# A change to a kernel

A Trainium2 kernel in Tile for eight cores. Each change is traced through the code before it is run; then its result is given, and at the end why.

## The inputs

From the reference program:

~~~python
D_MODEL = 1024
BATCH = 1
SEQ = 512
DEPTH = 2
A_HEADS = 4
A_HEAD_DIM = 256
A_WIDTH = A_HEADS * A_HEAD_DIM
A_CHUNK = 64
CONV_WIDTH = 4
B_GROUPS = 4
B_GROUP_DIM = 256
B_WIDTH = B_GROUPS * B_GROUP_DIM
POOL_WINDOWS = (2, 4, 8, 16)
C_HEADS = 16
C_HEAD_DIM = 64
C_WIDTH = C_HEADS * C_HEAD_DIM
KV_RANK = 256
IDX_HEADS = 4
IDX_DIM = 64
TOP_K_MAX = 256
Q_BLOCK = 128
NUM_BUCKETS = 32
MAX_DISTANCE = 128
EPS = 1e-6
N_EVEN = (DEPTH + 1) // 2
N_ODD = DEPTH // 2
EVEN_SPLITS = (A_WIDTH, A_WIDTH, A_WIDTH, A_WIDTH, A_WIDTH, 2 * A_HEADS, B_WIDTH, B_WIDTH)
EVEN_IN = sum(EVEN_SPLITS)
ODD_SPLITS = (C_WIDTH, KV_RANK, IDX_HEADS * IDX_DIM, IDX_DIM, IDX_HEADS, C_WIDTH)
ODD_IN = sum(ODD_SPLITS)
kernel_name = 'hybrid_mlstm_pool_dsa_gated'
_drawn_inputs = setup_float32
def setup_float32(seed: int = 0) -> dict:
    key = jax.random.key(0)
    ks = jax.random.split(key, 20)
    nrm = jax.random.normal
    f32 = jnp.float32
    b_i = 0.1 * nrm(ks[4], (N_EVEN, A_HEADS), f32)
    b_f = jnp.linspace(3.0, 6.0, A_HEADS, dtype=f32)[None] + 0.1 * nrm(ks[5], (N_EVEN, A_HEADS), f32)
    return {
        'x': nrm(ks[0], (BATCH, SEQ, D_MODEL), f32),
        'e_norm': 1.0 + 0.02 * nrm(ks[1], (N_EVEN, D_MODEL), f32),
        'e_w_in': nrm(ks[2], (N_EVEN, D_MODEL, EVEN_IN), f32) * D_MODEL ** -0.5,
        'e_conv': nrm(ks[3], (N_EVEN, CONV_WIDTH, 2 * A_WIDTH), f32) * CONV_WIDTH ** -0.5,
        'e_b_if': jnp.concatenate([b_i, b_f], axis=-1),
        'e_g_head': 1.0 + 0.02 * nrm(ks[6], (N_EVEN, A_HEADS, A_HEAD_DIM), f32),
        'e_w_pool': nrm(ks[7], (N_EVEN, B_GROUPS, B_GROUP_DIM, B_GROUP_DIM), f32) * B_GROUP_DIM ** -0.5,
        'e_s_pool': 1.0 + 0.02 * nrm(ks[8], (N_EVEN, B_WIDTH), f32),
        'e_w_out': nrm(ks[9], (N_EVEN, A_WIDTH + B_WIDTH, D_MODEL), f32) * (A_WIDTH + B_WIDTH) ** -0.5,
        'o_norm': 1.0 + 0.02 * nrm(ks[10], (N_ODD, D_MODEL), f32),
        'o_w_in': nrm(ks[11], (N_ODD, D_MODEL, ODD_IN), f32) * D_MODEL ** -0.5,
        'o_g_kv': 1.0 + 0.02 * nrm(ks[12], (N_ODD, KV_RANK), f32),
        'o_w_uk': nrm(ks[13], (N_ODD, KV_RANK, C_WIDTH), f32) * KV_RANK ** -0.5,
        'o_w_uv': nrm(ks[14], (N_ODD, KV_RANK, C_WIDTH), f32) * KV_RANK ** -0.5,
        'o_g_q': 1.0 + 0.02 * nrm(ks[15], (N_ODD, C_HEAD_DIM), f32),
        'o_g_k': 1.0 + 0.02 * nrm(ks[16], (N_ODD, C_HEAD_DIM), f32),
        'o_w_out': nrm(ks[17], (N_ODD, C_WIDTH, D_MODEL), f32) * C_WIDTH ** -0.5,
        'rel_bias': 0.5 * nrm(ks[18], (NUM_BUCKETS, C_HEADS), f32),
    }
def setup_float32(seed=0):
    import zlib
    import numpy as np
    out = dict(_drawn_inputs(seed))
    spreads = {}
    factors = {'e_norm': 2.727,
     'e_g_head': 5.667,
     'e_s_pool': 6.663,
     'o_norm': 5.295,
     'o_g_kv': 8.0,
     'o_g_q': 8.0,
     'o_g_k': 8.0}
    for name, (base, spread) in spreads.items():
        noise = np.random.default_rng([zlib.crc32(name.encode()), seed]).standard_normal(out[name].shape)
        drawn = base * np.exp(spread * noise) if base else spread * noise
        out[name] = __import__('jax').numpy.asarray(drawn.astype(out[name].dtype))
    for name, factor in factors.items():
        out[name] = (out[name] * factor).astype(out[name].dtype)
    return out
def setup_inputs():
    return {k: jnp.asarray(v).astype(jnp.bfloat16) for k, v in setup_float32(0).items()}
~~~

## The kernel

This version passes the check below. Parts that the changes do not touch are left out, as marked.

~~~python
import math
from contextlib import ExitStack
import ml_dtypes
import numpy as np
import concourse.bass as bass
from concourse import mybir
from concourse.libnrt import (
    TRN2_NUM_CORES_PER_NODE,
    PhysicalAddress,
    get_dma_mask_from_physical,
    logical_to_physical_core_id,
)
from concourse.kernels.custom_comms.mesh import (
    tile_mesh_allgather_device,
    tile_mesh_alltoall_device,
)
AF = mybir.ActivationFunctionType
ALU = mybir.AluOpType
AX = mybir.AxisListType
F32 = mybir.dt.float32
BF = mybir.dt.bfloat16
FH = mybir.dt.float16
G = [list(range(8))]
EPS = 1e-6
NODE = TRN2_NUM_CORES_PER_NODE
def input_shard_spec():
    return {
        "e_g_head": (None, ("core_a", "core_b"), "hbm"),
        "e_s_pool": (None, ("core_a", "core_b", "hbm")),
        "e_w_pool": (None, ("core_a", "core_b"), None, "hbm"),
    }
def pair_exchange(tc, out, in_):
    with tc.collective(replica_groups=G, shared_outs=[out], sems=2) as cc:
        arrived, passed = cc.sems
        sig = cc.remote_sem_update_broadcast(passed).ins
        for arm in tc.SwitchCoreId([mybir.EngineType.Pool]):
            node = arm.node_id_4 & 1
            me = arm.pa.phys % NODE
            local = next(
                lg for lg in range(NODE)
                if logical_to_physical_core_id(lg, node, trn_type="TRN2") == me
            )
            peer = logical_to_physical_core_id(local ^ 1, node, trn_type="TRN2")
            mask = get_dma_mask_from_physical(me, peer)
            assert bin(mask).count("1") == 16
            pa = PhysicalAddress.from_phys(peer)
            cc.remote_dma_fused([
                bass.RemoteDMATransfer(
                    dma_engine_mask=mask,
                    srcs=[in_],
                    dsts=[bass.Dst(out, rid=pa.rid, pnc=pa.pnc, write_sem=arrived.sem)],
                    alu_op=bass.HOSTGEN_ALU_COPY,
                )
            ])
        cc.wait_inc(arrived, 16, acquire=[out])
        cc.wait_inc(passed, sig.remote_sem_inc(), acquire=[out])
def _tables():
    bf = ml_dtypes.bfloat16
# ... lines 59 to 61 left out
    ii = np.tile(e64, (2, 2))
# ... lines 63 to 68 left out
    blk = np.kron(np.eye(2, dtype=np.float32), np.ones((64, 64), np.float32))
# ... lines 70 to 93 left out
def kernel(tc, ins, outs):
    nc = tc.nc
    V, A, P, T, SY = nc.vector, nc.scalar, nc.gpsimd, nc.tensor, nc.sync
    ds = bass.ds
# ... lines 98 to 104 left out
    ftab = nc.dram_tensor("ftab", [16, 1024], BF)
    vD = nc.dram_tensor("vD", [512, 1024], FH)
    pid = nc.sync.partition_id()
    ENG = {mybir.EngineType.PE, mybir.EngineType.Activation, mybir.EngineType.DVE}
    with ExitStack() as st:
        st.enter_context(tc.manual_schedule(engines=ENG))
        cp = st.enter_context(tc.sbuf_pool(name="cp", bufs=1))
        wout = cp.tile([128, 16, 1024], BF, name="wout")
        owin = cp.tile([128, 8, 2628], BF, name="owin")
        BT = cp.tile([128, 8, 512], BF, name="BT")
        identb = cp.tile([128, 128], BF, name="identb")
        identh = cp.tile([128, 128], FH, name="identh")
        matb = cp.tile([128, 5, 128], BF, name="matb")
        matf = cp.tile([128, 3, 128], F32, name="matf")
        onesf = cp.tile([128, 128], F32, name="onesf")
        onesb = cp.tile([128, 128], BF, name="onesb")
        mhalf = cp.tile([128, 4], F32, name="mhalf")
        pcore = cp.tile([128, 158], F32, name="pcore")
        prm0 = cp.tile([128, 8], F32, name="prm0")
        prm = cp.tile([128, 22], F32, name="prm")
        ctile = cp.tile([128, 256], F32, name="ctile")
        xown = cp.tile([128, 1024], BF, name="xown")
        acc = cp.tile([128, 512], F32, name="acc")
        ydA = cp.tile([128, 8, 130], BF, name="ydA")
        ydB = cp.tile([128, 8, 128], BF, name="ydB")
        identf, tri, iif = matf[:, 0, :], matf[:, 1, :], matf[:, 2, :]
        blk = matb[:, 4, :]
        pp = st.enter_context(tc.psum_pool(name="pp", bufs=1))
        turn_ = [0]
        def ps(shape, dt=F32, b=None):
            if b is None:
                turn_[0] += 1
                b = turn_[0] % 8
            return pp.tile(shape, dt, tag="b%d" % b, name="ps")
        def keep_warm(n, src, b=None):
            p = ps([128, 512], b=b)
            for _ in range(n):
                T.matmul(p[:], lhsT=src[:, 0:128], rhs=src, start=True, stop=True)
        with ExitStack() as s0:
# ... lines 144 to 146 left out
            def big():
                return tp.tile([128, 512], F32, tag="big", name="big")
            prow0 = lp.tile([8, 128], BF, name="prow0")
            prow = lp.tile([22, 128], BF, name="prow")
            xs = lp.tile([128, 4, 1024], BF, name="xs")
            xhi = lp.tile([128, 8, 512], BF, name="xhi")
            xlo = lp.tile([128, 8, 512], BF, name="xlo")
            win = [lp.tile([128, 8, 128], BF, name="win%d" % i) for i in range(6)]
            wv = lp.tile([128, 8, 136], BF, name="wv")
            wp_ = lp.tile([128, 2, 128], BF, name="wp_")
            bif = lp.tile([128, 8], BF, name="bif")
            psrc = lp.tile([128, 4, 512], BF, name="psrc")
            pdst = lp.tile([128, 4, 512], BF, name="pdst")
            usrc = lp.tile([128, 2, 512], BF, name="usrc")
            udst = lp.tile([128, 2, 512], BF, name="udst")
            ysA = lp.tile([128, 8, 130], BF, name="ysA")
            ysB = lp.tile([128, 8, 128], BF, name="ysB")
# ... lines 164 to 168 left out
            ow3 = ins["o_w_in"][0].rearrange("(k p) n -> p k n", p=128)
            def wload(i, base):
                SY.dma_start(out=win[i][:], in_=w3[:, :, ds(base + pid * 128, 128)])
            def after(t, probe):
                P.tensor_copy(out=t, in_=probe)
            SY.dma_start(out=xs[:, 0, :], in_=x3[:, 0, :])
            SY.dma_start(out=identb[:], in_=d_ident[:, :])
            for j in range(1, 4):
                SY.dma_start(out=xs[:, j, :], in_=x3[:, j, :])
            SY.dma_start(out=prow0[:], in_=ins["e_norm"][0].rearrange("(k p) -> k p", p=128))
            SY.dma_start(out=wv[:, :, 128:136], in_=w3[:, :, 5120:5128])
            SY.dma_start(out=wv[:, :, 0:128], in_=w3[:, :, ds(2048 + pid * 128, 128)])
            wload(0, 0)
            SY.dma_start(out=matf[:], in_=d_matf[:, :, :])
            SY.dma_start(out=prow[0:4, :], in_=ins["e_conv"][0][:, ds(pid * 128, 128)])
            SY.dma_start(out=prow[4:8, :], in_=ins["e_conv"][0][:, ds(1024 + pid * 128, 128)])
# ... lines 185 to 197 left out
            oh = lp.tile([32, 1024], BF, name="oh")
            rb = lp.tile([32, 16], BF, name="rb")
# ... lines 200 to 216 left out
            ssx = lp.tile([128, 4], F32, name="ssx")
            rst = lp.tile([128, 4], F32, name="rst")
            def square(j):
                junk = tj.tile([128, 1024], BF, tag="junk", name="junk")
                A.activation(junk[:], xs[:, j, :], AF.Square, accum_out=ssx[:, j:j + 1])
            def vsquare(j):
                junk = tj.tile([128, 1024], BF, tag="junk", name="junk")
                V.tensor_tensor_reduce(out=junk[:], in0=xs[:, j, :], in1=xs[:, j, :], op0=ALU.mult, op1=ALU.add,
                                       scale=1.0, scalar=0.0, accum_out=ssx[:, j:j + 1])
# ... lines 226 to 230 left out
            V.tensor_copy(out=prm0[:], in_=pst[:])
            def xT(k):
                pt = ps([128, 512], BF, 3 + k % 5)
                for j in range(4):
                    T.transpose(pt[:, j * 128:(j + 1) * 128], xs[:, j, k * 128:(k + 1) * 128], identb[:])
                A.activation(xhi[:, k, :], pt[:], AF.Copy, scale=prm0[:, k:k + 1])
                V.scalar_tensor_tensor(out=xlo[:, k, :], in0=pt[:], scalar=prm0[:, k:k + 1], in1=xhi[:, k, :],
                                       op0=ALU.mult, op1=ALU.subtract)
            def projk(p, i, k):
                T.matmul(p[:], lhsT=win[i][:, k, :], rhs=xhi[:, k, :], start=(k == 0), stop=False)
                T.matmul(p[:], lhsT=win[i][:, k, :], rhs=xlo[:, k, :], start=False, stop=(k == 7))
            def proj(i, b):
                p = ps([128, 512], b=b)
                for k in range(8):
                    projk(p, i, k)
                return p
            def diag_of(eng, col, row):
                dg = row.rearrange("p (j f) -> p j f", j=4)
                eng.tensor_tensor(out=dg, in0=identb[:].unsqueeze(1).to_broadcast([128, 4, 128]),
                                  in1=col.unsqueeze(2).to_broadcast([128, 4, 128]), op=ALU.mult)
                return row
            def bcast_mm(dgs, b):
                pb = ps([128, 512], b=b)
                for i, dg in enumerate(dgs):
                    T.matmul(pb[:], lhsT=onesb[:], rhs=dg, start=(i == 0),
                             stop=(i == len(dgs) - 1))
                return pb
            vhi = lp.tile([128, 4, 128], BF, name="vhi")
            vlo = lp.tile([128, 4, 128], BF, name="vlo")
            gat8 = lp.tile([128, 4, 8], F32, name="gat8")
            gat = lp.tile([128, 4, 2], F32, name="gat")
            half = lp.tile([128, 2], F32, name="half")
            rsB = lp.tile([128, 512], F32, name="rsB")
            cbq = lp.tile([128, 520], F32, name="cbq")
            cbk = lp.tile([128, 520], F32, name="cbk")
            ub = lp.tile([128, 520], F32, name="ub")
            sa = lp.tile([128, 520], F32, name="sa")
            sb = lp.tile([128, 520], F32, name="sb")
            c4 = lambda n: lp.tile([128, 4], F32, name=n)
            ab, lf, pre, bcol, acol, mcol, em, den = (
                c4(n) for n in ("ab", "lf", "pre", "bcol", "acol", "mcol", "em", "den"))
            rsh = lp.tile([128, 4], BF, name="rsh")
            rsl = lp.tile([128, 4], BF, name="rsl")
            ach = lp.tile([128, 4], BF, name="ach")
# ... lines 275 to 288 left out
            for k in range(8):
                if k + 4 < 8:
                    xT(k + 4)
# ... lines 292 to 296 left out
                projk(pq, 0, k)
                if k == 5:
# ... lines 299 to 301 left out
                if k == 6:
                    prb = bcast_mm(dgs, 7)
                    A.copy(out=rsB[:], in_=prb[:])
            for jj in range(2):
                V.tensor_tensor(out=gat8[:, 2 * jj:2 * jj + 2, :], in0=pv[jj][:, :, 128:136],
# ... lines 307 to 315 left out
            def evac(p, cb, i):
                V.tensor_tensor(out=cb[:, 8:520], in0=p[:], in1=rsB[:], op=ALU.mult)
                c = big()
                A.activation(c[:], cb[:, 8:520], AF.Copy, scale=prm[:, 4 * i + 3:4 * i + 4])
                return c
            def tap(c, cb, i, j):
                V.scalar_tensor_tensor(out=c[:], in0=cb[:, 5 + j:517 + j], scalar=prm[:, 4 * i + j:4 * i + j + 1],
                                       in1=c[:], op0=ALU.mult, op1=ALU.add)
            def tanh(c):
                th = big()
                A.activation(th[:], c[:], AF.Tanh, scale=0.5)
                return th
            def silu_mul(c, th):
                s2 = big()
                V.scalar_tensor_tensor(out=s2[:], in0=th[:], scalar=1.0, in1=c[:], op0=ALU.add, op1=ALU.mult)
                return s2
            def silu_hi(s2, i):
                A.activation(psrc[:, 2 * i, :], s2[:], AF.Copy, scale=(1.0 if i == 0 else 1.0 / 64))
            def silu_lo(s2, i):
                V.scalar_tensor_tensor(out=psrc[:, 2 * i + 1, :], in0=s2[:], scalar=(1.0 if i == 0 else 1.0 / 64),
                                       in1=psrc[:, 2 * i, :], op0=ALU.mult, op1=ALU.subtract)
# ... lines 337 to 362 left out
            fsb = lp.tile([16, 1024], BF, name="fsb")
# ... lines 364 to 375 left out
            MB = lp.tile([128, 512], F32, name="MB")
# ... lines 377 to 380 left out
            DT = [lp.tile([128, 512 - 128 * j], F32, name="DT%d" % j) for j in range(4)]
            for j in range(4):
                A.activation(DT[j][:], MB[:, j * 128:512], AF.Exp, scale=-1.0, bias=acol[:, j:j + 1])
            pair_exchange(tc, pdst[:], psrc[:])
            for j in range(4):
                P.affine_select(out=DT[j][:, 0:128], in_=DT[j][:, 0:128], pattern=[[1, 128]], compare_op=ALU.is_ge,
                                fill=0.0, base=0, channel_multiplier=-1)
            mbh = lp.tile([1, 512], BF, name="mbh")
# ... lines 389 to 392 left out
            after(owin[0:1, 4, 0:1], pdst[0:1, 0, 0:1])
            SY.dma_start(out=owin[:, 4:8, 0:1024], in_=ow3[:, 4:8, 0:1024])
            def gate_z(p):
                z = big()
                V.tensor_tensor(out=z[:], in0=p[:], in1=rsB[:], op=ALU.mult)
                return z
            def gate_th(z):
                th = big()
                A.activation(th[:], z[:], AF.Tanh, scale=0.5)
                return th
            def gate_s(z, th, name):
                s2 = lp.tile([128, 512], F32, name=name)
                V.scalar_tensor_tensor(out=s2[:], in0=th[:], scalar=1.0, in1=z[:], op0=ALU.add, op1=ALU.mult)
                return s2
# ... lines 407 to 429 left out
            WH, WL = [], []
            for j in range(4):
# ... lines 432 to 442 left out
                wh = lp.tile([128, w], BF, name="wh%d" % j)
                wl = lp.tile([128, w], BF, name="wl%d" % j)
                A.copy(out=wh[:], in_=wf[:, 0:w])
                V.tensor_tensor(out=wl[:], in0=wf[:, 0:w], in1=wh[:], op=ALU.subtract)
                if j == 1:
                    osc = gate_z(po)
                    tho = lp.tile([128, 512], F32, name="tho")
# ... lines 450 to 452 left out
            pY = ps([128, 512], b=0)
# ... lines 454 to 460 left out
            def put_hi(y, dst):
                A.copy(out=dst[:, :, 0:64], in_=y[:].rearrange("p (s f) -> p s f", s=8))
            def put_lo(y, dst):
                yv = y[:].rearrange("p (s f) -> p s f", s=8)
                V.tensor_tensor(out=dst[:, :, 64:128], in0=yv, in1=dst[:, :, 0:64], op=ALU.subtract)
            pM = ps([128, 4], b=1)
            for j in range(4):
                T.matmul(pM[:, j:j + 1], lhsT=mbh[:, j * 128:(j + 1) * 128], rhs=onesb[0:1, 0:1], start=True, stop=True)
            put_hi(yb, ysB)
            pza = proj(5, 2)
            za_ = gate_z(pza)
            put_lo(yb, ysB)
            tile_mesh_alltoall_device(tc, ydB[:], ysB[:], replica_groups=G)
# ... lines 474 to 486 left out
            V.tensor_tensor(out=mcol[:], in0=pM[:], in1=bcol[:], op=ALU.add)
            A.activation(em[:], mcol[:], AF.Exp, scale=-2.0)
            A.activation(den[:], pQ[:], AF.Square)
            V.tensor_tensor(out=den[:], in0=den[:], in1=em[:], op=ALU.max)
            ho = lp.tile([128, 512], F32, name="ho")
            V.scalar_tensor_tensor(out=ho[:], in0=tho[:], scalar=1.0, in1=pN[:], op0=ALU.add, op1=ALU.mult)
            sq = big()
            A.activation(sq[:], ho[:], AF.Square)
# ... lines 495 to 499 left out
            for n in range(2):
                hs = slice(n * 64, (n + 1) * 64)
                cs = slice(n * 512, (n + 1) * 512)
                T.matmul(pb[hs, :], lhsT=matb[:, 3, 0:64], rhs=xown[:, cs], start=True, stop=False)
            def outb(rs):
                for r in rs:
                    for b in range(2):
                        for n in range(2):
                            T.matmul(pb[n * 64:(n + 1) * 64, :], lhsT=ydB[:, r, b * 64:(b + 1) * 64],
                                     rhs=wout[:, 8 + r, n * 512:(n + 1) * 512], start=False, stop=(r == 7 and b == 1))
            outb(range(3))
# ... lines 511 to 517 left out
            outb(range(3, 8))
            A.copy(out=acc[:], in_=pb[:])
            P.tensor_copy(out=identh[:], in_=identb[:])
            io = lp.tile([128, 256], F32, name="io")
# ... lines 522 to 526 left out
        with ExitStack() as s1:
            lp = s1.enter_context(tc.sbuf_pool(name="mp", bufs=1))
            tp = s1.enter_context(tc.sbuf_pool(name="mt", bufs=2))
            wuk = lp.tile([128, 2, 1024], BF, name="wuk")
            wuv = lp.tile([128, 2, 1024], BF, name="wuv")
            wo = lp.tile([128, 8, 1024], BF, name="wo")
            after(wuk[0:1, 0, 0:1], ydA[0:1, 0, 0:1])
            SY.dma_start(out=wuk[:], in_=ins["o_w_uk"][0].rearrange("(k p) n -> p k n", p=128))
            SY.dma_start(out=wuv[:], in_=ins["o_w_uv"][0].rearrange("(k p) n -> p k n", p=128))
# ... lines 536 to 540 left out
            epsc = lp.tile([128, 1], F32, name="epsc")
            V.memset(epsc[:], EPS)
            qbd = lp.tile([128, 8, 128], FH, name="qbd")
            P.memset(qbd[:], 0.0)
            g2 = lp.tile([128, 1], F32, name="g2")
            P.tensor_tensor(out=g2[:], in0=prm[:, 18:19], in1=prm[:, 19:20], op=ALU.mult)
            P.tensor_scalar(out=g2[:], in0=g2[:], scalar1=-0.125, scalar2=None, op0=ALU.mult)
            xf = lp.tile([128, 4, 2, 64], F32, name="xf")
            xn = lp.tile([128, 4, 2, 128], BF, name="xn")
            xnh = lp.tile([128, 4, 2, 64], FH, name="xnh")
            ss1 = lp.tile([128, 1], F32, name="ss1")
            rs1 = lp.tile([128, 1], F32, name="rs1")
            with ExitStack() as s2:
# ... lines 554 to 556 left out
                hsc = lp.tile([128, 4], F32, name="hsc")
# ... lines 558 to 569 left out
                junk = tp.tile([128, 512], F32, tag="junk", name="junk")
# ... lines 571 to 595 left out
                def qi_pair(m):
                    for k in range(8):
                        T.matmul(pQI[:, m, :, :].rearrange("p a f -> p (a f)"),
                                 lhsT=owin[:, (k % 2) * 4 + k // 2, 1280 + m * 128:1408 + m * 128],
                                 rhs=xn[:, k // 2, k % 2, :], start=(k == 0), stop=(k == 7))
                qi_pair(0)
                dgr = lp.tile([64, 64], F32, name="dgr")
                V.tensor_scalar(out=dgr[:], in0=identf[0:64, 0:64], scalar1=rs1[0:64, :], scalar2=None, op0=ALU.mult)
                kir = lp.tile([128, 2, 64], F32, name="kir")
                V.tensor_scalar(out=kir[:], in0=pKI[:, 0:64].unsqueeze(1).to_broadcast([128, 2, 64]), scalar1=rs1[:],
                                scalar2=None, op0=ALU.mult)
                wir = lp.tile([128, 4], F32, name="wir")
# ... lines 608 to 613 left out
                kis_s = lp.tile([128, 128], BF, name="kis_s")
                V.tensor_copy(out=kis_s[:, 0:64], in_=pk[:])
                V.tensor_tensor(out=kis_s[:, 64:128], in0=pk[:], in1=kis_s[:, 0:64], op=ALU.subtract)
                kiG = lp.tile([128, 8, 128], BF, name="kiG")
                tile_mesh_allgather_device(tc, kiG[:], kis_s[:], "R p f -> S p R f", replica_groups=G)
                after(owin[0:1, 0, 1604:1605], kiG[0:1, 0, 0:1])
                SY.dma_start(out=owin[:, :, 1604:2628], in_=ow3[:, :, 1604:2628])
                pW = ps([128, 4])
                T.matmul(pW[:], lhsT=iif, rhs=wir[:], start=True, stop=True)
                qlo = lp.tile([128, 2, 64], F32, name="qlo")
# ... lines 624 to 628 left out
                qiT = lp.tile([128, 2, 2, 64], BF, name="qiT")
# ... lines 630 to 633 left out
                wid = lp.tile([128, 4], F32, name="wid")
                V.tensor_copy(out=wid[:], in_=pW[:])
                def colproj(base, m):
                    p = ps([128, m, 64])
                    for i in range(m):
                        for k in range(8):
                            T.matmul(p[:, i, :], lhsT=owin[:, k, base + i * 128:base + (i + 1) * 128], rhs=xnh[:, k % 4, k // 4, :],
                                     start=(k == 0), stop=(k == 7))
                    return p
                def rnorm(p, ones, m, width, name):
                    sq_ = tp.tile([128, m, 64], BF, tag="sq%d" % m, name="sq")
                    A.activation(sq_[:], p[:], AF.Square)
                    s = ps([128, 512 if m == 8 else 64])
                    if m == 8:
                        T.matmul(s[:], lhsT=ones, rhs=sq_[:].rearrange("p a f -> p (a f)"), start=True, stop=True)
                    else:
                        for i in range(m):
                            T.matmul(s[:], lhsT=ones, rhs=sq_[:, i, :], start=(i == 0), stop=(i == m - 1))
                    r = lp.tile([128, 512 if m == 8 else 64], F32, name=name)
                    A.activation(r[:], s[:], AF.Ln, scale=1.0 / width, bias=epsc[:])
                    A.activation(r[:], r[:], AF.Exp, scale=-0.5)
                    return r
                pC = colproj(1024, 2)
                sc = lp.tile([128, 256], F32, name="sc")
                for h in range(4):
# ... lines 659 to 663 left out
                    r = tp.tile([128, 256], F32, tag="ri", name="ri")
# ... lines 665 to 667 left out
                ckT = lp.tile([128, 2, 64], FH, name="ckT")
                ckf = lp.tile([128, 2, 64], F32, name="ckf")
                for i in range(2):
                    A.activation(ckf[:, i, :], pC[:, i, :], AF.Copy, scale=prm[:, 20 + i:21 + i])
                rc = rnorm(pC, onesb[:], 2, 256, "rc")
                P.tensor_tensor(out=ckT[:], in0=ckf[:], in1=rc[:].unsqueeze(1).to_broadcast([128, 2, 64]), op=ALU.mult)
                pK = ps([128, 8, 64])
# ... lines 675 to 678 left out
                kf = lp.tile([128, 8, 64], F32, name="kf")
                A.copy(out=kf[:], in_=pK[:])
                rk = rnorm(pK, blk, 8, 64, "rk")
                vsend = lp.tile([64, 1024], FH, name="vsend")
                for n in range(2):
                    p = ps([64, 512])
                    for i in range(2):
                        T.matmul(p[:], lhsT=ckT[:, i, :], rhs=wuv[:, i, n * 512:(n + 1) * 512], start=(i == 0),
                                 stop=(i == 1))
                    A.copy(out=vsend[:, n * 512:(n + 1) * 512], in_=p[:])
                ksend = lp.tile([128, 512], FH, name="ksend")
                P.tensor_tensor(out=ksend[:], in0=kf[:].rearrange("p a f -> p (a f)"), in1=rk[:], op=ALU.mult)
                kG = lp.tile([128, 8, 512], FH, name="kG")
                with tc.collective(replica_groups=G, shared_outs=[kG[:], vD[:, :]], sems=2) as cc:
                    i2 = cc.remote_dma_broadcast_einops(vD[:, :], vsend[:], remote_sem=cc.sems[1], repeat="R p f -> S (R p) f")
                    i1 = cc.remote_dma_broadcast_einops(kG[:], ksend[:], remote_sem=cc.sems[0], repeat="R p f -> S p R f")
                    cc.wait_inc(cc.sems[1], i2, acquire=[vD[:, :]])
                    cc.wait_inc(cc.sems[0], i1, acquire=[kG[:]])
                vS = lp.tile([128, 4, 1024], FH, name="vS")
                SY.dma_start(out=vS[:], in_=vD[:, :].rearrange("(j p) f -> p j f", p=128))
                after(wo[0:1, 0, 0:1], kG[0:1, 0, 0:1])
                SY.dma_start(out=wo[:], in_=ins["o_w_out"][0].rearrange("(k p) n -> p k n", p=128))
                pQ = colproj(0, 8)
                qf = lp.tile([128, 8, 64], F32, name="qf")
                A.activation(qf[:], pQ[:], AF.Copy, scale=g2[:])
                rq = rnorm(pQ, blk, 8, 64, "rq")
# ... lines 705 to 708 left out
                pZ = colproj(1604, 8)
                zt = lp.tile([128, 8, 64], F32, name="zt")
                zs = lp.tile([128, 8, 64], F32, name="zs")
                A.activation(zs[:], pZ[:], AF.Copy, scale=0.5)
                A.activation(zt[:], pZ[:], AF.Tanh, scale=0.5)
                szT = lp.tile([128, 8, 64], F32, name="szT")
                P.tensor_tensor(out=szT[:], in0=zt[:], in1=zs[:], op=ALU.mult)
                P.tensor_tensor(out=szT[:], in0=szT[:], in1=zs[:], op=ALU.add)
                lst = lp.tile([128, 128], F32, name="lst")
                wk = [lp.tile([128, 256], F32, name="wk%d" % i) for i in range(2)]
# ... lines 719 to 726 left out
                lb = lp.tile([128, 128], F32, name="lb")
                th = lp.tile([128, 1], F32, name="th")
# ... lines 729 to 733 left out
                mb = lp.tile([128, 256], BF, name="mb")
                V.tensor_scalar(out=mb[:], in0=sc[:], scalar1=th[:], scalar2=1e30, op0=ALU.is_lt, op1=ALU.mult)
            base = turn_[0] + 1
            bank = lambda i, shape: pp.tile(shape, F32, tag="b%d" % ((base + i) % 8), name="pa")
            oz = lp.tile([128, 8, 64], BF, name="oz")
            pF = [bank(0, [128, 512]), bank(4, [128, 512])]
            LT, PE_, DG = {}, {}, {}
            def logits(i):
                LT[i] = bank(1 + i % 3, [128, 512])
                T.matmul(LT[i][:], lhsT=qbd[:, i, :], rhs=kG[:, :, i * 64:(i + 1) * 64], start=True, stop=False)
                T.matmul(LT[i][:], lhsT=matb[:, 0, :], rhs=BT[:, i, :], start=False, stop=(i >= 2))
            def mask(i):
                T.matmul(LT[i][:, 0:256], lhsT=matb[:, 1, :], rhs=mb[:], start=False, stop=False)
                T.matmul(LT[i][:, 256:512], lhsT=matb[:, 2, :], rhs=mb[:], start=False, stop=True)
            NM, SM, PT, ST, PO = {}, {}, {}, {}, {}
            LM = {}
            mbs = lp.tile([128, 512], BF, name="mbs")
            def rmax(i):
                NM[i] = tp.tile([128, 1], F32, tag="nm", bufs=4, name="nm")
                if i < 2:
                    V.tensor_reduce(out=NM[i][:], in_=LT[i][:], axis=AX.X, op=ALU.min)
                else:
                    LM[i] = tp.tile([128, 512], F32, tag="lm", bufs=3, name="lm")
                    V.tensor_tensor_reduce(out=LM[i][:], in0=LT[i][:], in1=mbs[:], op0=ALU.add, op1=ALU.min,
                                           scale=1.0, scalar=3e38, accum_out=NM[i][:])
            def expo(i):
                PE_[i] = tp.tile([128, 512], FH, tag="pe", bufs=3, name="pe")
                SM[i] = tp.tile([128, 1], F32, tag="sm", bufs=4, name="sm")
                A.activation(PE_[i][:], (LT if i < 2 else LM)[i][:], AF.Exp, scale=-1.0,
                             bias=NM[i][:], accum_out=SM[i][:])
            def diag(i):
                V.reciprocal(out=SM[i][:], in_=SM[i][:])
                DG[i] = tp.tile([128, 128], FH, tag="dg", bufs=3, name="dg")
                P.tensor_scalar(out=DG[i][:], in0=identh[:], scalar1=SM[i][:], scalar2=None, op0=ALU.mult)
            def turn(i):
                PT[i] = bank(5 + i % 2, [128, 4, 128])
                for j in range(4):
                    T.matmul(PT[i][:, j, :], lhsT=PE_[i][:, j * 128:(j + 1) * 128], rhs=DG[i][:], start=True, stop=True)
            def copy(i):
                ST[i] = tp.tile([128, 4, 128], FH, tag="sT", name="sT")
                if i in (2, 5):
                    V.tensor_copy(out=ST[i][:], in_=PT[i][:])
                else:
                    A.copy(out=ST[i][:], in_=PT[i][:])
            def values(i):
                PO[i] = bank(7, [128, 128])
                for j in range(4):
                    T.matmul(PO[i][:], lhsT=vS[:, j, i * 128:(i + 1) * 128], rhs=ST[i][:, j, :], start=(j == 0),
                             stop=(j == 3))
            def gated(i):
                for a in range(2):
                    h_ = slice(a * 64, a * 64 + 64)
                    V.tensor_tensor(out=oz[h_, i, :], in0=PO[i][h_, h_], in1=szT[h_, i, :], op=ALU.mult)
            def project(i):
                for n in range(2):
                    T.matmul(pF[n][n * 64:(n + 1) * 64, :], lhsT=oz[:, i, :], rhs=wo[:, i, n * 512:(n + 1) * 512],
                             start=False, stop=(i == 7))
# ... lines 791 to 795 left out
            for i in range(8):
# ... lines 797 to 807 left out
            for s in range(10):
# ... lines 809 to 812 left out
                if s < 8:
                    turn(s)
                    copy(s)
# ... lines 816 to 819 left out
                if 1 <= s < 9:
                    values(s - 1)
                    gated(s - 1)
                if 2 <= s:
                    project(s - 2)
            fin = [lp.tile([128, 512], BF, name="fin%d" % n) for n in range(2)]
            fG = [lp.tile([128, 8, 512], BF, name="fG")] * 2
# ... lines 827 to 829 left out
            with tc.collective(replica_groups=G, shared_outs=[fG[0][hs[0]], fG[1][hs[1]]], sems=2) as cc:
                inc = [cc.remote_dma_broadcast_einops(fG[n][hs[n]], fin[n][hs[n]], remote_sem=cc.sems[n],
                                                      repeat="R p f -> S p R f") for n in range(2)]
                for n in range(2):
                    cc.wait_inc(cc.sems[n], inc[n], acquire=[fG[n][hs[n]]])
            for n in range(2):
                (SY if n else A).dma_start(
# ... lines 837 to 839 left out
~~~

## The check

Each version is built for the chip and then run in the instruction-level simulator with its race detector on. The run must end, and the outputs must be finite and agree with the reference within bounds. A version can fail by a data race, a semaphore race, a deadlock, NaN or inf, wrong values, a read of memory that it has not written, or a refusal by the build. The simulator fills memory that was never written with NaN and refuses most reads of bytes that still belong to an earlier tile. Tile gives a tile its slot at its first write; tiles of one tag take their slots in the order in which the code first writes them, while other ready work may be reordered; a deadlock over slots is found when the kernel is built.

## Change 1, to the kernel above

~~~diff
--- before.py
+++ after.py
@@ -125,6 +125,7 @@
         ctile = cp.tile([128, 256], F32, name="ctile")
         xown = cp.tile([128, 1024], BF, name="xown")
         acc = cp.tile([128, 512], F32, name="acc")
+        xs = cp.tile([128, 4, 1024], BF, name="xs")
         ydA = cp.tile([128, 8, 130], BF, name="ydA")
         ydB = cp.tile([128, 8, 128], BF, name="ydB")
         identf, tri, iif = matf[:, 0, :], matf[:, 1, :], matf[:, 2, :]
@@ -148,7 +149,6 @@
                 return tp.tile([128, 512], F32, tag="big", name="big")
             prow0 = lp.tile([8, 128], BF, name="prow0")
             prow = lp.tile([22, 128], BF, name="prow")
-            xs = lp.tile([128, 4, 1024], BF, name="xs")
             xhi = lp.tile([128, 8, 512], BF, name="xhi")
             xlo = lp.tile([128, 8, 512], BF, name="xlo")
             win = [lp.tile([128, 8, 128], BF, name="win%d" % i) for i in range(6)]
@@ -176,9 +176,9 @@
             for j in range(1, 4):
                 SY.dma_start(out=xs[:, j, :], in_=x3[:, j, :])
             SY.dma_start(out=prow0[:], in_=ins["e_norm"][0].rearrange("(k p) -> k p", p=128))
+            wload(0, 0)
+            SY.dma_start(out=wv[:, :, 0:128], in_=w3[:, :, ds(2048 + pid * 128, 128)])
             SY.dma_start(out=wv[:, :, 128:136], in_=w3[:, :, 5120:5128])
-            SY.dma_start(out=wv[:, :, 0:128], in_=w3[:, :, ds(2048 + pid * 128, 128)])
-            wload(0, 0)
             SY.dma_start(out=matf[:], in_=d_matf[:, :, :])
             SY.dma_start(out=prow[0:4, :], in_=ins["e_conv"][0][:, ds(pid * 128, 128)])
             SY.dma_start(out=prow[4:8, :], in_=ins["e_conv"][0][:, ds(1024 + pid * 128, 128)])
@@ -286,15 +286,18 @@
                     dgs = [diag_of(P, rsh[:], usrc[:, 0, :]), diag_of(P, rsl[:], usrc[:, 1, :])]
             pv = [ps([128, 2, 136], b=b) for b in range(2)]
             pq = ps([128, 512], b=2)
-            for k in range(8):
-                if k + 4 < 8:
-                    xT(k + 4)
+            def v_k(k):
                 for j in range(4):
                     T.matmul(pv[j // 2][:, j % 2, :], lhsT=xhi[:, k, j * 128:(j + 1) * 128], rhs=wv[:, k, :],
                              start=(k == 0 and j % 2 == 0), stop=False)
                     T.matmul(pv[j // 2][:, j % 2, :], lhsT=xlo[:, k, j * 128:(j + 1) * 128], rhs=wv[:, k, :],
                              start=False, stop=(k == 7 and j % 2 == 1))
+            for k in range(8):
+                if k + 4 < 8:
+                    xT(k + 4)
                 projk(pq, 0, k)
+                if k >= 2:
+                    v_k(k - 2)
                 if k == 5:
                     pst = ps([128, 22], BF, 6)
                     T.transpose(pst[:], prow[:, :], identb[0:22, 0:22])
@@ -302,6 +305,8 @@
                 if k == 6:
                     prb = bcast_mm(dgs, 7)
                     A.copy(out=rsB[:], in_=prb[:])
+            v_k(6)
+            v_k(7)
             for jj in range(2):
                 V.tensor_tensor(out=gat8[:, 2 * jj:2 * jj + 2, :], in0=pv[jj][:, :, 128:136],
                                 in1=rst[:, 2 * jj:2 * jj + 2].unsqueeze(2).to_broadcast([128, 2, 8]), op=ALU.mult)
@@ -379,8 +384,14 @@
             silu_lo(s2k, 1)
             V.tensor_tensor_scan(out=MB[:], data0=pa[:], data1=mhalf[:, 0:1].to_broadcast([128, 512]), initial=0.0, op0=ALU.max, op1=ALU.max)
             DT = [lp.tile([128, 512 - 128 * j], F32, name="DT%d" % j) for j in range(4)]
+            dd = big()[:].rearrange("p (j f) -> p j f", j=4)
             for j in range(4):
-                A.activation(DT[j][:], MB[:, j * 128:512], AF.Exp, scale=-1.0, bias=acol[:, j:j + 1])
+                V.tensor_scalar(out=dd[:, j, :], in0=MB[:, j * 128:(j + 1) * 128], scalar1=acol[:, j:j + 1],
+                                scalar2=-80.0, op0=ALU.subtract, op1=ALU.max)
+            for j in range(4):
+                A.activation(DT[j][:, 0:128], dd[:, j, :], AF.Exp, scale=-1.0)
+            for j in range(3):
+                A.activation(DT[j][:, 128:], MB[:, (j + 1) * 128:512], AF.Exp, scale=-1.0, bias=acol[:, j:j + 1])
             pair_exchange(tc, pdst[:], psrc[:])
             for j in range(4):
                 P.affine_select(out=DT[j][:, 0:128], in_=DT[j][:, 0:128], pattern=[[1, 128]], compare_op=ALU.is_ge,
@@ -392,6 +403,10 @@
             po = proj(4, 3)
             after(owin[0:1, 4, 0:1], pdst[0:1, 0, 0:1])
             SY.dma_start(out=owin[:, 4:8, 0:1024], in_=ow3[:, 4:8, 0:1024])
+            wuk, wuv = xs[:, 0:2, :], xs[:, 2:4, :]
+            for t, w in ((wuk, "o_w_uk"), (wuv, "o_w_uv")):
+                after(t[0:1, 0, 0:1], pdst[0:1, 0, 0:1])
+                SY.dma_start(out=t, in_=ins[w][0].rearrange("(k p) n -> p k n", p=128))
             def gate_z(p):
                 z = big()
                 V.tensor_tensor(out=z[:], in0=p[:], in1=rsB[:], op=ALU.mult)
@@ -450,6 +465,12 @@
                     A.activation(tho[:], osc[:], AF.Tanh, scale=0.5)
                 WH.append(wh)
                 WL.append(wl)
+            pM = ps([128, 4], b=1)
+            for j in range(4):
+                T.matmul(pM[:, j:j + 1], lhsT=mbh[:, j * 128:(j + 1) * 128], rhs=onesb[0:1, 0:1], start=True, stop=True)
+            V.tensor_tensor(out=mcol[:], in0=pM[:], in1=bcol[:], op=ALU.add)
+            A.activation(em[:], mcol[:], AF.Exp, scale=-2.0)
+            pza = proj(5, 2)
             pY = ps([128, 512], b=0)
             n = 0
             for i, src in enumerate((usrc, udst)):
@@ -463,11 +484,7 @@
             def put_lo(y, dst):
                 yv = y[:].rearrange("p (s f) -> p s f", s=8)
                 V.tensor_tensor(out=dst[:, :, 64:128], in0=yv, in1=dst[:, :, 0:64], op=ALU.subtract)
-            pM = ps([128, 4], b=1)
-            for j in range(4):
-                T.matmul(pM[:, j:j + 1], lhsT=mbh[:, j * 128:(j + 1) * 128], rhs=onesb[0:1, 0:1], start=True, stop=True)
             put_hi(yb, ysB)
-            pza = proj(5, 2)
             za_ = gate_z(pza)
             put_lo(yb, ysB)
             tile_mesh_alltoall_device(tc, ydB[:], ysB[:], replica_groups=G)
@@ -484,12 +501,10 @@
                     T.matmul(pN[:, 128 * j:512], lhsT=vv[:, j, :], rhs=ww[j][:], start=(n == 0), stop=(n == 11))
                     n += 1
             sza = gate_s(za_, gate_th(za_), "sza")
-            V.tensor_tensor(out=mcol[:], in0=pM[:], in1=bcol[:], op=ALU.add)
-            A.activation(em[:], mcol[:], AF.Exp, scale=-2.0)
             A.activation(den[:], pQ[:], AF.Square)
-            V.tensor_tensor(out=den[:], in0=den[:], in1=em[:], op=ALU.max)
             ho = lp.tile([128, 512], F32, name="ho")
             V.scalar_tensor_tensor(out=ho[:], in0=tho[:], scalar=1.0, in1=pN[:], op0=ALU.add, op1=ALU.mult)
+            V.tensor_tensor(out=den[:], in0=den[:], in1=em[:], op=ALU.max)
             sq = big()
             A.activation(sq[:], ho[:], AF.Square)
             ya = big()
@@ -507,7 +522,7 @@
                         for n in range(2):
                             T.matmul(pb[n * 64:(n + 1) * 64, :], lhsT=ydB[:, r, b * 64:(b + 1) * 64],
                                      rhs=wout[:, 8 + r, n * 512:(n + 1) * 512], start=False, stop=(r == 7 and b == 1))
-            outb(range(3))
+            outb(range(1))
             pR = ps([128, 4], b=5)
             for j in range(4):
                 T.matmul(pR[:, j:j + 1], lhsT=sq[:, j * 128:(j + 1) * 128], rhs=onesf[:, 0:1], start=True, stop=True)
@@ -515,7 +530,7 @@
                                    in0=den[:].unsqueeze(2).to_broadcast([128, 4, 2]), scalar=4 * EPS * 128,
                                    in1=pR[:].unsqueeze(2).to_broadcast([128, 4, 2]), op0=ALU.mult, op1=ALU.add)
             tile_mesh_alltoall_device(tc, ydA[:].bitcast(mybir.dt.uint16), ysA[:].bitcast(mybir.dt.uint16), replica_groups=G)
-            outb(range(3, 8))
+            outb(range(1, 8))
             A.copy(out=acc[:], in_=pb[:])
             P.tensor_copy(out=identh[:], in_=identb[:])
             io = lp.tile([128, 256], F32, name="io")
@@ -527,17 +542,14 @@
         with ExitStack() as s1:
             lp = s1.enter_context(tc.sbuf_pool(name="mp", bufs=1))
             tp = s1.enter_context(tc.sbuf_pool(name="mt", bufs=2))
-            wuk = lp.tile([128, 2, 1024], BF, name="wuk")
-            wuv = lp.tile([128, 2, 1024], BF, name="wuv")
             wo = lp.tile([128, 8, 1024], BF, name="wo")
-            after(wuk[0:1, 0, 0:1], ydA[0:1, 0, 0:1])
-            SY.dma_start(out=wuk[:], in_=ins["o_w_uk"][0].rearrange("(k p) n -> p k n", p=128))
-            SY.dma_start(out=wuv[:], in_=ins["o_w_uv"][0].rearrange("(k p) n -> p k n", p=128))
             after(BT[0:1, 0, 0:1], ydA[0:1, 0, 0:1])
             after(BT[64:65, 0, 0:1], ydA[64:65, 0, 0:1])
             for hh in range(2):
                 src = bass.AP(ftab, hh * 1024 + 448 - 64 * pid, [[1, 64], [2048, 8], [1, 512]])
                 SY.dma_start(out=BT[hh * 64:(hh + 1) * 64, :, :], in_=src)
+            after(owin[0:1, 0, 1604:1605], ydA[0:1, 0, 0:1])
+            SY.dma_start(out=owin[:, :, 1604:2628], in_=ow3[:, :, 1604:2628])
             epsc = lp.tile([128, 1], F32, name="epsc")
             V.memset(epsc[:], EPS)
             qbd = lp.tile([128, 8, 128], FH, name="qbd")
@@ -616,8 +628,8 @@
                 V.tensor_tensor(out=kis_s[:, 64:128], in0=pk[:], in1=kis_s[:, 0:64], op=ALU.subtract)
                 kiG = lp.tile([128, 8, 128], BF, name="kiG")
                 tile_mesh_allgather_device(tc, kiG[:], kis_s[:], "R p f -> S p R f", replica_groups=G)
-                after(owin[0:1, 0, 1604:1605], kiG[0:1, 0, 0:1])
-                SY.dma_start(out=owin[:, :, 1604:2628], in_=ow3[:, :, 1604:2628])
+                after(wo[0:1, 0, 0:1], kiG[0:1, 0, 0:1])
+                SY.dma_start(out=wo[:], in_=ins["o_w_out"][0].rearrange("(k p) n -> p k n", p=128))
                 pW = ps([128, 4])
                 T.matmul(pW[:], lhsT=iif, rhs=wir[:], start=True, stop=True)
                 qlo = lp.tile([128, 2, 64], F32, name="qlo")
@@ -640,7 +652,7 @@
                             T.matmul(p[:, i, :], lhsT=owin[:, k, base + i * 128:base + (i + 1) * 128], rhs=xnh[:, k % 4, k // 4, :],
                                      start=(k == 0), stop=(k == 7))
                     return p
-                def rnorm(p, ones, m, width, name):
+                def rnorm_sum(p, ones, m):
                     sq_ = tp.tile([128, m, 64], BF, tag="sq%d" % m, name="sq")
                     A.activation(sq_[:], p[:], AF.Square)
                     s = ps([128, 512 if m == 8 else 64])
@@ -649,11 +661,17 @@
                     else:
                         for i in range(m):
                             T.matmul(s[:], lhsT=ones, rhs=sq_[:, i, :], start=(i == 0), stop=(i == m - 1))
-                    r = lp.tile([128, 512 if m == 8 else 64], F32, name=name)
+                    return s
+                def rnorm_rest(s, width, name):
+                    r = lp.tile([128, s.shape[1]], F32, name=name)
                     A.activation(r[:], s[:], AF.Ln, scale=1.0 / width, bias=epsc[:])
                     A.activation(r[:], r[:], AF.Exp, scale=-0.5)
                     return r
                 pC = colproj(1024, 2)
+                ckT = lp.tile([128, 2, 64], FH, name="ckT")
+                ckf = lp.tile([128, 2, 64], F32, name="ckf")
+                for i in range(2):
+                    A.activation(ckf[:, i, :], pC[:, i, :], AF.Copy, scale=prm[:, 20 + i:21 + i])
                 sc = lp.tile([128, 256], F32, name="sc")
                 for h in range(4):
                     p = ps([128, 256])
@@ -665,48 +683,46 @@
                     A.activation(r[:], p[:], AF.Relu)
                     V.scalar_tensor_tensor(out=sc[:], in0=r[:], scalar=wid[:, h:h + 1],
                                            in1=(ctile[:] if h == 0 else sc[:]), op0=ALU.mult, op1=ALU.add)
-                ckT = lp.tile([128, 2, 64], FH, name="ckT")
-                ckf = lp.tile([128, 2, 64], F32, name="ckf")
-                for i in range(2):
-                    A.activation(ckf[:, i, :], pC[:, i, :], AF.Copy, scale=prm[:, 20 + i:21 + i])
-                rc = rnorm(pC, onesb[:], 2, 256, "rc")
+                sC = rnorm_sum(pC, onesb[:], 2)
+                rc = rnorm_rest(sC, 256, "rc")
                 P.tensor_tensor(out=ckT[:], in0=ckf[:], in1=rc[:].unsqueeze(1).to_broadcast([128, 2, 64]), op=ALU.mult)
+                pQ = colproj(0, 8)
                 pK = ps([128, 8, 64])
                 for m in range(8):
                     for i in range(2):
                         T.matmul(pK[:, m, :], lhsT=wuk[:, i, m * 128:(m + 1) * 128], rhs=ckT[:, i, :], start=(i == 0),
                                  stop=(i == 1))
+                sQ = rnorm_sum(pQ, blk, 8)
+                qf = lp.tile([128, 8, 64], F32, name="qf")
+                A.activation(qf[:], pQ[:], AF.Copy, scale=g2[:])
+                pV = [ps([64, 512]) for _ in range(2)]
+                for n in range(2):
+                    for i in range(2):
+                        T.matmul(pV[n][:], lhsT=ckT[:, i, :], rhs=wuv[:, i, n * 512:(n + 1) * 512], start=(i == 0),
+                                 stop=(i == 1))
+                sK = rnorm_sum(pK, blk, 8)
                 kf = lp.tile([128, 8, 64], F32, name="kf")
                 A.copy(out=kf[:], in_=pK[:])
-                rk = rnorm(pK, blk, 8, 64, "rk")
+                pZ = colproj(1604, 8)
+                rk = rnorm_rest(sK, 64, "rk")
+                ksend = lp.tile([128, 512], FH, name="ksend")
+                P.tensor_tensor(out=ksend[:], in0=kf[:].rearrange("p a f -> p (a f)"), in1=rk[:], op=ALU.mult)
                 vsend = lp.tile([64, 1024], FH, name="vsend")
                 for n in range(2):
-                    p = ps([64, 512])
-                    for i in range(2):
-                        T.matmul(p[:], lhsT=ckT[:, i, :], rhs=wuv[:, i, n * 512:(n + 1) * 512], start=(i == 0),
-                                 stop=(i == 1))
-                    A.copy(out=vsend[:, n * 512:(n + 1) * 512], in_=p[:])
-                ksend = lp.tile([128, 512], FH, name="ksend")
-                P.tensor_tensor(out=ksend[:], in0=kf[:].rearrange("p a f -> p (a f)"), in1=rk[:], op=ALU.mult)
+                    A.copy(out=vsend[:, n * 512:(n + 1) * 512], in_=pV[n][:])
                 kG = lp.tile([128, 8, 512], FH, name="kG")
                 with tc.collective(replica_groups=G, shared_outs=[kG[:], vD[:, :]], sems=2) as cc:
+                    i1 = cc.remote_dma_broadcast_einops(kG[:], ksend[:], remote_sem=cc.sems[0], repeat="R p f -> S p R f")
                     i2 = cc.remote_dma_broadcast_einops(vD[:, :], vsend[:], remote_sem=cc.sems[1], repeat="R p f -> S (R p) f")
-                    i1 = cc.remote_dma_broadcast_einops(kG[:], ksend[:], remote_sem=cc.sems[0], repeat="R p f -> S p R f")
+                    cc.wait_inc(cc.sems[0], i1, acquire=[kG[:]])
                     cc.wait_inc(cc.sems[1], i2, acquire=[vD[:, :]])
-                    cc.wait_inc(cc.sems[0], i1, acquire=[kG[:]])
                 vS = lp.tile([128, 4, 1024], FH, name="vS")
                 SY.dma_start(out=vS[:], in_=vD[:, :].rearrange("(j p) f -> p j f", p=128))
-                after(wo[0:1, 0, 0:1], kG[0:1, 0, 0:1])
-                SY.dma_start(out=wo[:], in_=ins["o_w_out"][0].rearrange("(k p) n -> p k n", p=128))
-                pQ = colproj(0, 8)
-                qf = lp.tile([128, 8, 64], F32, name="qf")
-                A.activation(qf[:], pQ[:], AF.Copy, scale=g2[:])
-                rq = rnorm(pQ, blk, 8, 64, "rq")
+                rq = rnorm_rest(sQ, 64, "rq")
                 rq3 = rq[:].rearrange("p (a f) -> p a f", a=8)
                 for a in range(2):
                     h_ = slice(a * 64, a * 64 + 64)
                     P.tensor_tensor(out=qbd[h_, :, a * 64:a * 64 + 64], in0=qf[h_, :, :], in1=rq3[h_, :, :], op=ALU.mult)
-                pZ = colproj(1604, 8)
                 zt = lp.tile([128, 8, 64], F32, name="zt")
                 zs = lp.tile([128, 8, 64], F32, name="zs")
                 A.activation(zs[:], pZ[:], AF.Copy, scale=0.5)
@@ -757,14 +773,14 @@
                     V.tensor_tensor_reduce(out=LM[i][:], in0=LT[i][:], in1=mbs[:], op0=ALU.add, op1=ALU.min,
                                            scale=1.0, scalar=3e38, accum_out=NM[i][:])
             def expo(i):
-                PE_[i] = tp.tile([128, 512], FH, tag="pe", bufs=3, name="pe")
+                PE_[i] = tp.tile([128, 512], FH, tag="pe", bufs=4, name="pe")
                 SM[i] = tp.tile([128, 1], F32, tag="sm", bufs=4, name="sm")
                 A.activation(PE_[i][:], (LT if i < 2 else LM)[i][:], AF.Exp, scale=-1.0,
                              bias=NM[i][:], accum_out=SM[i][:])
             def diag(i):
                 V.reciprocal(out=SM[i][:], in_=SM[i][:])
                 DG[i] = tp.tile([128, 128], FH, tag="dg", bufs=3, name="dg")
-                P.tensor_scalar(out=DG[i][:], in0=identh[:], scalar1=SM[i][:], scalar2=None, op0=ALU.mult)
+                (P if i < 6 else V).tensor_scalar(out=DG[i][:], in0=identh[:], scalar1=SM[i][:], scalar2=None, op0=ALU.mult)
             def turn(i):
                 PT[i] = bank(5 + i % 2, [128, 4, 128])
                 for j in range(4):
@@ -793,7 +809,8 @@
             for i in range(3):
                 logits(i)
             pw = bank(6, [128, 512])
-            for i in range(8):
+            T.matmul(pw[:, 0:8], lhsT=identf, rhs=lst[:, 80:88], start=True, stop=True)
+            for i in range(9):
                 T.matmul(pw[:], lhsT=identb[:], rhs=wout[:, 0, 0:512], start=True, stop=True)
             mask(0)
             LT["m"] = bank(7, [128, 512])
@@ -805,23 +822,24 @@
             expo(0)
             rmax(1)
             diag(0)
-            for s in range(10):
+            for s in range(11):
                 if s + 2 < 8:
                     rmax(s + 2)
                 if s + 1 < 8:
                     expo(s + 1)
                 if s < 8:
                     turn(s)
-                    copy(s)
+                if 1 <= s < 9:
+                    copy(s - 1)
                 if s + 1 < 8:
                     diag(s + 1)
                 if s + 3 < 8:
                     logits(s + 3)
-                if 1 <= s < 9:
-                    values(s - 1)
-                    gated(s - 1)
-                if 2 <= s:
-                    project(s - 2)
+                if 2 <= s < 10:
+                    values(s - 2)
+                    gated(s - 2)
+                if 3 <= s:
+                    project(s - 3)
             fin = [lp.tile([128, 512], BF, name="fin%d" % n) for n in range(2)]
             fG = [lp.tile([128, 8, 512], BF, name="fG")] * 2
             hs = [slice(n * 64, (n + 1) * 64) for n in range(2)]
~~~

### Trace

1. The diff, hunk by hunk.
 - `xs` moves from `lp` to `cp`.
 - Loads of `win[0]` and `wv` swap order.
 - The value matmuls become `v_k`, run two trips late (banks 0, 1).
 - `DT` is computed in two parts, with a new `big` tile `dd`.
 - `wuk`, `wuv` become views of `xs`, loaded after `pdst`.
 - `pM` (b1), `pza` (b2), `mcol`, `em` move above `pY`; the `den` max moves below `ho`.
 - `outb` splits 1+7.
 - `owin[:, :, 1604:2628]` and `wo` load earlier.
 - `rnorm` splits; `pQ`, `pV`, `pZ` reorder in the rotating banks; the `kG`/`vD` sends swap.
 - Tag `pe` gets 4 slots; `diag` 6 and 7 go to V; `pw` gains two matmuls; the head loop gains a stage.

2. Space. `xs` is 4·1024·2 = 8192 bytes per partition, added to `cp` and removed from the first `lp`, so that scope's total is unchanged. In the second scope it replaces `wuk` and `wuv`, 4096 bytes each. Only the fourth `pe` slot is new, 1024 bytes. Growth is small.

3. Does the new weight load overwrite `xs` too early? `xs` is read by `xT` on PE and by the squares. `after(t[0:1, 0, 0:1], pdst[0:1, 0, 0:1])` and the following `SY.dma_start(out=t, ...)` both write `xs` itself under that tile, so the readers are tracked predecessors and the write-after-read is waited for. `xs[:, 0:2, :]` is [128, 2, 1024], matching 256 rows as (k p). The later reads `wuk[:, i, ...]` and `wuv[:, i, ...]` name the same bytes and follow the DMA. The pool of `xs` does not close in between, since `cp` outlives both scopes.

4. The loop variables `t, w`: the later `[128, w]` needs its own assignment. Those lines are left out; nothing printed shows `w` set before this loop.

5. `v_k`. Trip 0: `xT(4)` (bank 7), `projk(pq, 0, 0)` (bank 2), no `v_k`. Trip 2 runs `v_k(0)`; trip 7 runs `v_k(5)`; 6 and 7 follow, before `gat8` reads `pv`. In bank 0, j=0 at k=0 starts and clears the bank's bits, and j=1 without start overwrites where they are clear, as the Trainium skill's PSUM page describes. `xT` uses 3 + k%5, `pst` 6 and `prb` 7, never 0 to 2. `xhi` and `xlo` persist over all k. All 8 products are accumulated.

6. `DT`. `dd` is max(MB − a, −80) for the diagonal block, and Exp with scale −1 gives exp(a − MB) capped at e^80, finite. The entries kept by `affine_select` are those with column ≥ partition, where the scan makes `MB` at least about a, so the cap does not touch them. Off the diagonal, j=0 writes 384 columns from `MB[:, 128:512]`, j=2 writes 128, and j=3 has none to write. Every column of `DT` is written. The tensor_scalar is fp32 in SBUF with one pointer and one immediate, legal.

7. Can `dd` exhaust tag `big`? Its slot count is left out. Its last reader is the fourth diagonal Exp, right after the writes in ACT order, and those wait on V only. Nothing printed keeps an older `big` waiting on something behind `dd`.

8. `pM` and `pza`. `pM` needs `mbh`, made earlier, and V reads it at once, so bank 1 frees sooner. `pza` holds bank 2 across `pY` (bank 0) until `za_`. In V's order `mcol` follows the `wl` writes and precedes `yb`; PE's order agrees. `den` is squared by ACT, then maxed by V before the `pR` combination reads it. `ho` does not use `den`.

9. `outb(range(1))` then `range(1, 8)` covers r 0 to 7 with stop at r=7; `pR` has bank 5 as before.

10. `owin` columns 1604:2628 have `pZ` as reader, later. `wo` is first written by `after(wo..., kiG...)`, then the DMA; `project` reads later.

11. Rotating banks, with `pC` at c. The score tiles take c+1..c+4, `sC` c+5, `pQ` c+6, `pK` c+7, `sQ` c, `pV` c+1 and c+2, `sK` c+3, `pZ` c+4. Is `pC` free when `sQ` starts? Its readers are the two `ckf` copies and a Square, all ahead of Square(pQ) on ACT, which `sQ` needs anyway. The score tiles are read by Relu ahead of those. The count is 13 calls before and after, so `base` does not shift.

12. Circular waits there? PE: sC, pQ, pK, sQ, pV, sK, pZ. ACT: Square pC, Ln, Exp, Square pQ, `qf`, Square pK, `kf`, `rk`, `vsend`, `rq`, `zs`. `pK` needs `ckT` from Pool, which needs only `rc`. Each ACT entry needs PE work already listed ahead of anything waiting on it. `sq8` has two slots for its two tiles. The swapped sends keep semaphore 0 with `kG` and 1 with `vD`, and each is waited by its own increment.

13. Head loop. s=0: turn(0). s=1: turn(1), copy(0). s=2: turn(2), copy(1), values(0). s=3 adds project(0). s=10: project(7), with stop. turn(s+1) reuses the bank of PT[s−1], copied in trip s. ST[s−1] reuses the slot of ST[s−3], read by values(s−3) in trip s−1; two slots suffice. DG[6] on V needs DG[3] freed by turn(3), two trips earlier. PO sits in one bank, and gated(s−2) precedes values(s−1). oz[s−3] is written in trip s−1, before project. Cycle-free.

14. `pw[:, 0:8]` is an fp32 matmul of `identf` with `lst[:, 80:88]`. `lst` has 128 columns; its writing lines are left out, so the eleventh group is not shown. V's list work lies ahead of the masks and needs nothing behind this matmul. `pw` has no printed reader and the next start clears it. V's `tensor_scalar` for DG takes an fp16 tensor and fp32 pointer, legal.

15. No fault follows from the printed lines. The riskiest new access is the weight DMA into `xs`, closed by both writes naming the `cp` tile its readers use. Remaining doubt lies in the `big` slot count and the `lst` columns. The forecast is a pass.

Verdict before the run: it passes the check (chance of passing: 86 in 100).

### Result

The version passed the check.

## Why change 1 passed

A near version produced NaN or inf:

~~~text
concourse.bass_interp.WorkerFailure: Worker process crashed during simulation: 2 (exit code 1), 3 (exit code 1), 4 (exit code 1), 5 (exit code 1), 7 (exit code 1), 8 (exit code 1)
Worker 2 raised bass_rust.NonfiniteError: lst_2226 has 2 nan elements, 0.09765625%
(The other workers' errors are in this exception's `raised`, and on stderr.)
~~~

From that version to this one:

~~~diff
--- before.py
+++ after.py
@@ -385,6 +385,12 @@
             V.tensor_tensor_scan(out=MB[:], data0=pa[:], data1=mhalf[:, 0:1].to_broadcast([128, 512]), initial=0.0, op0=ALU.max, op1=ALU.max)
             DT = [lp.tile([128, 512 - 128 * j], F32, name="DT%d" % j) for j in range(4)]
+            dd = big()[:].rearrange("p (j f) -> p j f", j=4)
             for j in range(4):
-                A.activation(DT[j][:], MB[:, j * 128:512], AF.Exp, scale=-1.0, bias=acol[:, j:j + 1])
+                V.tensor_scalar(out=dd[:, j, :], in0=MB[:, j * 128:(j + 1) * 128], scalar1=acol[:, j:j + 1],
+                                scalar2=-80.0, op0=ALU.subtract, op1=ALU.max)
+            for j in range(4):
+                A.activation(DT[j][:, 0:128], dd[:, j, :], AF.Exp, scale=-1.0)
+            for j in range(3):
+                A.activation(DT[j][:, 128:], MB[:, (j + 1) * 128:512], AF.Exp, scale=-1.0, bias=acol[:, j:j + 1])
             pair_exchange(tc, pdst[:], psrc[:])
             for j in range(4):
@@ -804,5 +810,5 @@
                 logits(i)
             pw = bank(6, [128, 512])
-            T.matmul(pw[:, 0:16], lhsT=identb[:], rhs=lst[:, 80:88].bitcast(BF), start=True, stop=True)
+            T.matmul(pw[:, 0:8], lhsT=identf, rhs=lst[:, 80:88], start=True, stop=True)
             for i in range(9):
                 T.matmul(pw[:], lhsT=identb[:], rhs=wout[:, 0, 0:512], start=True, stop=True)
~~~

The riskiest place is `T.matmul(pw[:, 0:8], lhsT=identf, rhs=lst[:, 80:88], start=True, stop=True)`. It feeds list values to PE, and the simulator's check refuses nonfinite operands. `lst` is F32 and `identf` is an F32 view of `matf`, so each element is read as the number that was written, and 8 columns match `pw[:, 0:8]`.

The near version read the same bytes as `lst[:, 80:88].bitcast(BF)`. The message fixes the view: 128 × 16 = 2048 elements, and 2/2048 is 0.09765625%. The F32 view has 1024 elements, where 2 would be about 0.195%. Splitting an fp32 word makes a second bf16 out of its low mantissa bits; where that half's exponent field is all ones and its fraction is nonzero, it is a NaN although the fp32 number is finite. The message gives no bit patterns, but a high half that is a NaN would make the whole fp32 word a NaN, and this version reads those words as F32 and passes. The other hunk, the clamp into `dd`, is not the repair: the kernel above passes with the same unclamped Exp, and the count of 2048 belongs to the bf16 view in the replaced matmul.

The rule comes from the message and the code: an operand is judged in the dtype it is accessed as. The product itself has no printed reader, and the following `pw[:]` matmul with `start=True` overwrites it, so the run stopped on an operand. What a chip would do with that operand was not run.

The trace in hindsight. The forecast was right. Step 14 is the deciding place: it takes the operands as fp32, finds no printed reader of `pw` and notes that the next start clears it. It asks who writes `lst[:, 80:88]`, but not whether the bytes are finite in the dtype read, which is what the near version got wrong; step 15 then ranks the `xs` weight DMA as riskiest. Two steps slip in harmless details. Step 12 says that `ckT` needs only `rc`, but it also reads `ckf`, which ACT copies earlier. Step 11's "ahead of those" is too wide, because the Relus now follow the `ckf` copies, though they still precede both Squares. The recounts agree: 13 bank calls, 1024 bytes for the `pe` slot, and the trips of step 13. Steps 4, 7 and 14 rested on left-out lines (`w`, the `big` slots, the `lst` writers); the pass settles those doubts for the simulator.

To carry over. When a matmul added only for timing reads a buffer through a `bitcast`, check that the bytes are finite in the new dtype: the low half of a finite fp32 can be a bf16 NaN, and the simulator stops on it even if the product is never read.
